# Encoder block with full and windowed attention, adaptive normalization and gated feed-forward

A Trainium2 kernel in Tile, and a series of changes to it. Each change is traced through the code, then its result is given.

Most weights arrive by DMA in `raw` tiles, are split into a high and a low `F32R` part, and are multiplied in `mm3` by three matmuls into PSUM banks, from which the Scalar and Vector engines evacuate. `form1` and `form2` call `pump` after each weight unit; `pump` runs what waits in `soon`, takes one entry of `later` and steps the first generator of `bg`, which spreads the modulation sums (`ada_mod`, `ada_gate`) and the reloads over the large products. When a generator ends, `advance` goes straight on to the next, so the ending call costs no pump of its own. SBUF pools are stacked on a left and a right side and released phase by phase, and each tag's `bufs` slots count for the whole life of its pool. Tile orders instructions by the reads and writes of each tile in the order in which the code makes them.

## The inputs

The reference program's inputs, by name, type and shape:

~~~text
x: float32 [1, 512, 2048]
c: float32 [1, 2048]
w_ada: float32 [1, 2048, 12288]
b_ada: float32 [1, 12288]
norm1_w: float32 [1, 2048]
w_in: float32 [1, 2048, 8704]
q_norm_w: float32 [1, 128]
k_norm_w: float32 [1, 128]
nat_rpb: float32 [1, 8, 15, 31]
w_oa: float32 [1, 1024, 2048]
w_ob: float32 [1, 1024, 2048]
w_out: float32 [1, 2048, 2048]
norm2_w: float32 [1, 2048]
w_ffn_gate: float32 [1, 2048, 5632]
w_ffn_up: float32 [1, 2048, 5632]
w_ffn_down: float32 [1, 5632, 2048]
final_w: float32 [2048]
~~~

## The kernel

This version passes the check below.

~~~python
import collections
import functools
import itertools
from contextlib import ExitStack
import numpy as np
import concourse.bass as bass
import concourse.tile as tile
from concourse import mybir
from concourse._compat import with_exitstack
from concourse.masks import make_identity
F32 = mybir.dt.float32
F32R = mybir.dt.float32r
AF = mybir.ActivationFunctionType
ALU = mybir.AluOpType
AX = mybir.AxisListType
P = 128
D = 2048
T = 512
NT = T // P
KT = D // P
HD = 128
GRID_W = 64
ROWS = T // GRID_W
WIN = 16
HALF = WIN // 2
DFF = 5632
FT = DFF // P
EPS = 1e-6
SCALE = HD ** -0.5
NEG = -1.0e30
QA, KA, VA, QB, KB, VB, GA, GB = 0, 1024, 1280, 1536, 2560, 3584, 4608, 6656
RPB_R, RPB_C = 2 * ROWS - 1, 2 * WIN - 1
TB_PAD = 240
TB_LEN = 945
TB_RUN = 720
def token_order(a):
    n, d = a.shape
    return np.ascontiguousarray(a.reshape(ROWS, GRID_W, d).transpose(1, 0, 2)).reshape(n, d)
def grid_order(a):
    n, d = a.shape
    return np.ascontiguousarray(a.reshape(GRID_W, ROWS, d).transpose(1, 0, 2)).reshape(n, d)
SLICES = [(0, 1), (1, 2)] + [(k, k + 2) for k in range(2, KT, 2)]
def rope_tables():
    t = np.arange(T)
    row = (t // GRID_W).astype(np.float32)
    col = (t % GRID_W).astype(np.float32)
    ax = HD // 2
    inv = (np.float32(10000.0) ** (-np.arange(0, ax, 2, dtype=np.float32) / np.float32(ax))).astype(np.float32)
    ang = np.concatenate([row[:, None] * inv[None], col[:, None] * inv[None]], axis=-1).astype(np.float32)
    cos = np.repeat(np.cos(ang).astype(np.float32), 2, axis=1)
    sin = np.repeat(np.sin(ang).astype(np.float32), 2, axis=1)
    sin[:, 0::2] *= -1.0
    both = np.concatenate([token_order(cos), token_order(sin)], axis=1)
    return np.ascontiguousarray(both.reshape(NT, P, 2 * HD).transpose(1, 0, 2)).reshape(P, NT * 2 * HD)
def window_masks():
    def block(i, b0, b1):
        m = np.full((P, (b1 - b0) * P), NEG, np.float32)
        for p in range(P):
            col = i * WIN + p // ROWS
            cs = min(max(col - HALF, 0), GRID_W - WIN)
            for kc in range((i + b0) * WIN, (i + b1) * WIN):
                if cs <= kc < cs + WIN:
                    o = (kc - (i + b0) * WIN) * ROWS
                    m[p, o:o + ROWS] = 0.0
        return m
    return np.concatenate([block(1, -1, 2), block(0, 0, 2), block(NT - 1, -1, 1)], axis=1)
@with_exitstack
def encoder_block(ctx: ExitStack, tc, xp, c, w_ada, b_ada, norm1_w, w_in, q_norm_w, k_norm_w, tb,
                  w_oa, w_ob, w_out, norm2_w, w_gate, w_up, w_down, final_w, rope, wmask, out):
    nc = tc.nc
    V, S, G = nc.vector, nc.scalar, nc.gpsimd
    const = ctx.enter_context(tc.tile_pool(name="const", bufs=1))
    small = ctx.enter_context(tc.tile_pool(name="small", bufs=4))
    ps = ctx.enter_context(tc.tile_pool(name="ps", bufs=1, space=bass.MemoryType.PSUM))
    edge = ctx.enter_context(tc.tile_pool(name="edge", bufs=1, side="right"))
    edge.tile([P, 56], F32, name="edge")
    wp = tc.alloc_tile_pool(name="wp", bufs=3, side="right")
    io = tc.alloc_tile_pool(name="io", bufs=3, side="right")
    aside = tc.alloc_tile_pool(name="aside", bufs=2, side="right")
    wbufs = {"raw": 4, "w": 3, "at": 0}
    wq = None
    taken = collections.Counter()
    def buffer(tag, shape, dt, first, name=None):
        more = {"raw": 1, "whi": 2, "wlo": 2}[tag] if wq else 0
        taken[tag] += 1
        n = taken[tag] % (first + more)
        return (wp if n < first else wq).tile(shape, dt, tag=tag, name=name or tag, bufs=first if n < first else more)
    def raw_tile(name="raw"):
        return buffer("raw", [P, 1024], F32, wbufs["raw"], name)
    def wtile(tag, at=None):
        at = wbufs["at"] if at is None else at
        return buffer(tag, [P, 1024 + 64], F32R, wbufs["w"])[:, at:at + 1024]
    dram = ctx.enter_context(tc.tile_pool(name="dram", bufs=1, space=bass.MemoryType.DRAM))
    def bank(tag):
        return ps.tile([P, 512], F32, tag=tag, name=tag, bufs={"mm": 4, "S": 2, "T": 1, "Y": 1}[tag])
    const.tile([P, 32], F32, name="left_edge")
    ident = const.tile([P, P], F32, name="ident")
    make_identity(nc, ident)
    ones = const.tile([P, P], F32, name="ones")
    V.memset(ones, 1.0)
    ones_r = const.tile([P, P], F32R, name="ones_r")
    V.tensor_copy(ones_r, ones)
    def split(hi, lo, src, eng=V):
        S.activation(hi, src, AF.Copy)
        eng.tensor_sub(lo, src, hi)
    def pair(pool, tag, width, bufs):
        return (pool.tile([P, width], F32R, tag=tag + "h", name=tag + "h", bufs=bufs),
                pool.tile([P, width], F32R, tag=tag + "l", name=tag + "l", bufs=bufs))
    def mm3(o, lh, ll, rh, rl, start, stop, **kw):
        nc.tensor.matmul(o, lh, rh, start=start, stop=False, **kw)
        nc.tensor.matmul(o, lh, rl, start=False, stop=False, **kw)
        nc.tensor.matmul(o, ll, rh, start=False, stop=stop, **kw)
    def unit(w, k0, nk, c0, ncol):
        raw = raw_tile()
        r3 = raw[:, :nk * ncol].rearrange("p (k n) -> p k n", k=nk)
        nc.sync.dma_start(r3, w[k0 * P:(k0 + nk) * P, c0:c0 + ncol].rearrange("(k p) n -> p k n", p=P))
        return raw[:, :nk * ncol], r3
    def wsplit(w, k0, nk, c0, ncol, eng=V):
        raw, _ = unit(w, k0, nk, c0, ncol)
        hi, lo = wtile("whi"), wtile("wlo")
        split(hi[:, :nk * ncol], lo[:, :nk * ncol], raw, eng)
        v = lambda t: t[:, :nk * ncol].rearrange("p (k n) -> p k n", k=nk)
        return v(hi), v(lo)
    bg = []
    later = []
    soon = []
    def pump():
        due, soon[:] = soon[:], []
        for f in due:
            f()
        if later:
            later.pop(0)()
        advance()
    def advance():
        if bg:
            try:
                next(bg[0])
            except StopIteration:
                bg.pop(0)
                advance()
    def form1(ws, c0, g, xs, banks, evac, eng=V):
        nk = 8 // g
        n = len(xs)
        for k0 in range(0, n, nk):
            m = min(nk, n - k0)
            for w, bs in zip(ws, banks):
                hi, lo = wsplit(w, k0, m, c0, g * P, eng)
                for kk in range(m):
                    xh, xl = xs[k0 + kk]
                    for j in range(g):
                        sl = slice(j * P, (j + 1) * P)
                        mm3(bs[j], hi[:, kk, sl], lo[:, kk, sl], xh, xl, k0 + kk == 0, k0 + kk == n - 1)
                pump()
        for wi, bs in enumerate(banks):
            for j in range(g):
                evac(wi, j, bs[j])
    def form2(w, c0, xs, evac, r0=0, eng=V, tiles=range(NT)):
        n = len(xs)
        banks = {i: bank("mm") for i in tiles}
        for k0 in range(0, n, 2):
            m = min(2, n - k0)
            hi, lo = wsplit(w, r0 + k0, m, c0, 512, eng)
            for kk in range(m):
                xh, xl = xs[k0 + kk]
                for i in tiles:
                    sl = slice(i * P, (i + 1) * P)
                    mm3(banks[i], xh[:, sl], xl[:, sl], hi[:, kk], lo[:, kk], k0 + kk == 0, k0 + kk == n - 1)
            pump()
        for i in tiles:
            evac(i, banks[i])
    def rsqrt_mean(ssq, n, width):
        ms = small.tile([P, 24], F32, tag="ms", name="ms")[:, :width]
        r = small.tile([P, 24], F32, tag="rr", name="rr")[:, :width]
        t = small.tile([P, 24], F32, tag="rt", name="rt")[:, :width]
        V.tensor_scalar(ms, ssq, 1.0 / n, EPS, op0=ALU.mult, op1=ALU.add)
        S.activation(t, ms, AF.Sqrt)
        V.reciprocal(r, t)
        V.tensor_mul(t, r, r)
        V.tensor_mul(t, t, ms)
        V.tensor_scalar(t, t, -0.5, 1.5, op0=ALU.mult, op1=ALU.add)
        V.tensor_mul(r, r, t)
        return r
    def square(src, acc):
        junk = io.tile([P, 512], F32, tag="io", name="junk")
        S.activation(junk, src, AF.Square, accum_out=acc)
    def row_rstd(acc):
        ssq = small.tile([P, 1], F32, tag="ssq", name="ssq")
        V.reduce_sum(ssq, acc, axis=AX.X)
        return rsqrt_mean(ssq, D, 1)
    vrow = io.tile([P, 512], F32, tag="io", name="vrow")[:112, :P]
    row = lambda ap: ap.rearrange("o (k p) -> (o k) p", p=P)
    nc.scalar.dma_start(vrow[0:16], row(c))
    nc.scalar.dma_start(vrow[16:32], row(norm1_w))
    nc.scalar.dma_start(vrow[32:48], row(norm2_w))
    nc.scalar.dma_start(vrow[48:80], row(b_ada[:, 0:2 * D]))
    nc.scalar.dma_start(vrow[80:112], row(b_ada[:, 3 * D:5 * D]))
    vps = bank("Y")
    nc.tensor.transpose(vps[:, :112], vrow, ident[:112, :112])
    vec = const.tile([P, 112], F32, name="vec")
    V.tensor_copy(vec, vps[:, :112])
    cact = const.tile([P, KT], F32, name="cact")
    S.activation(cact, vec[:, 0:16], AF.Silu)
    n1, n2 = vec[:, 16:32], vec[:, 32:48]
    b_sh1, b_sc1, b_sh2, b_sc2 = (vec[:, 48 + 16 * i:64 + 16 * i] for i in range(4))
    s1 = const.tile([P, KT], F32, name="s1")
    t1 = const.tile([P, KT], F32, name="t1")
    s2 = const.tile([P, KT], F32, name="s2")
    t2 = const.tile([P, KT], F32, name="t2")
    accp = aside
    def ada_units(cols, w, pool=None):
        nj = len(cols)
        nk = 1024 // (nj * w)
        for k0 in range(0, KT, nk):
            raw = pool.tile([P, 1024], F32, tag="raw", name="raw", bufs=5) if pool else raw_tile()
            r4 = raw.rearrange("p (k c n) -> p k c n", k=nk, c=nj)
            for j, col in enumerate(cols):
                src = w_ada[k0 * P:(k0 + nk) * P, col:col + w]
                nc.sync.dma_start(r4[:, :, j], src.rearrange("(k p) n -> p k n", p=P))
            yield [(k0 + e, raw[:, e * nj * w:(e + 1) * nj * w]) for e in range(nk)]
    def ada_acc(cols, w, bias, pool=None):
        acc = accp.tile([P, 512], F32, tag="acc", name="acc", bufs=2)[:, :len(cols) * w]
        if bias:
            G.memset(acc, 0.0)
            nc.sync.dma_start(acc[0:1, :], b_ada[:, cols[0]:cols[0] + w])
        for parts in ada_units(cols, w, pool):
            for k, part in parts:
                if k == 0 and not bias:
                    V.tensor_scalar(acc, part, cact[:, k:k + 1], None, op0=ALU.mult)
                else:
                    V.scalar_tensor_tensor(acc, part, cact[:, k:k + 1], acc, op0=ALU.mult, op1=ALU.add)
            yield None
        yield acc
    def ada_done(y, k0, n, s, b_s, nw, t, b_t):
        sl = slice(k0, k0 + n)
        V.tensor_add(s[:, sl], y[:, :n], b_s[:, sl])
        V.tensor_add(t[:, sl], y[:, n:2 * n], b_t[:, sl])
        V.scalar_tensor_tensor(s[:, sl], s[:, sl], 1.0, nw[:, sl], op0=ALU.add, op1=ALU.mult)
    def ada_mod(sh, sc, k0, n, to, pool=None):
        for acc in ada_acc((sc + k0 * P, sh + k0 * P), n * P, False, pool):
            if acc is None:
                yield
        def total():
            y = bank("Y")
            for j in range(2 * n):
                nc.tensor.matmul(y[:, j:j + 1], acc[:, j * P:(j + 1) * P], ones[:, 0:1], start=True, stop=True)
            ada_done(y, k0, n, *to)
        if pool is None:
            soon.append(total)
        else:
            with tc.high_priority():
                total()
    def ada_gate(col, q, dst):
        for acc in ada_acc((col + q * 512,), 512, True):
            if acc is None:
                yield
        hi, lo = (io.tile([P, 512], F32R, tag="io", name="ada_s") for _ in range(2))
        split(hi, lo, acc)
        def total():
            y = bank("Y")
            nc.tensor.matmul(y, ones_r, hi, start=True, stop=False)
            nc.tensor.matmul(y, ones_r, lo, start=False, stop=True)
            o = io.tile([P, 512], F32, tag="io", name="ada_o")
            V.tensor_copy(o[0:1, :], y[0:1, :])
            nc.sync.dma_start(dst[q], o[0:1, :])
        soon.append(total)
    def rows(dst, src):
        for q in range(4):
            nc.sync.dma_start(dst[:, q * 512:(q + 1) * 512], src[q].partition_broadcast(P).rearrange("p o d -> p (o d)"))
    p_h = tc.alloc_tile_pool(name="p_h", bufs=1, side="left")
    xt = [[p_h.tile([P, 512], F32, tag=f"h{4 * q + i}h", name=f"xt{i}{q}") for q in range(4)]
          for i in range(NT)]
    p_q = tc.alloc_tile_pool(name="p_q", bufs=1, side="left")
    st = lambda dt: p_q.tile([P, 512], dt, tag="st", name="st", bufs=2 * NT)
    q_acc = [st(F32) for _ in range(NT)]
    rp = p_q.tile([P, NT, 2, HD], F32, name="rp")
    p_x = tc.alloc_tile_pool(name="p_x", bufs=1, side="right")
    g_acc = [p_x.tile([P, T], F32, name=f"g_acc{j}") for j in range(12)]
    ssq = p_x.tile([P, 64], F32, name="ssqx")[:, :NT]
    for i in range(NT):
        acc = small.tile([P, 4], F32, tag="acc4", name="acc4")
        bn = small.tile([P, 2, 6], F32, tag="bn", name="bn")
        mv = small.tile([P, 2], F32, tag="mv", name="mv")
        for q in range(4):
            nc.sync.dma_start(xt[i][q], xp[i * P:(i + 1) * P, q * 512:(q + 1) * 512])
            if q < 2:
                square(xt[i][q], acc[:, q:q + 1])
            else:
                V.bn_stats(bn[:, q - 2], xt[i][q])
        V.bn_aggr(mv, bn)
        V.tensor_mul(mv[:, 0:1], mv[:, 0:1], mv[:, 0:1])
        V.tensor_add(mv[:, 0:1], mv[:, 0:1], mv[:, 1:2])
        V.tensor_scalar(acc[:, 2:3], mv[:, 0:1], 1024.0, None, op0=ALU.mult)
        V.reduce_sum(ssq[:, i:i + 1], acc[:, :3], axis=AX.X)
    xnT = [p_h.tile([P, T], F32, tag=f"h{k}l", name=f"xnT{k}") for k in range(KT)]
    turn = itertools.cycle("SST")
    def transposed(q, r):
        for i in range(NT):
            if i % 2:
                S.activation(xt[i][q], xt[i][q], AF.Copy, scale=r[:, i:i + 1])
            else:
                V.tensor_scalar(xt[i][q], xt[i][q], r[:, i:i + 1], None, op0=ALU.mult)
        for k in range(4 * q, 4 * q + 4):
            tp = bank(next(turn))
            for i in range(NT):
                nc.tensor.transpose(tp[:, i * P:(i + 1) * P], xt[i][q][:, k % 4 * P:(k % 4 + 1) * P], ident)
            S.activation(xnT[k], tp, AF.Copy)
    sg_a = [dram.tile([P, T], F32, name=f"sga{j}") for j in range(KT)]
    sg_b = [dram.tile([P, T], F32, name=f"sgb{j}") for j in range(KT)]
    kv_b = [bank("mm") for _ in range(NT)]
    slices = SLICES
    ada_to = (s1, b_sc1, n1, t1, b_sh1)
    hT = []
    def ada1(k0, k1):
        n = k1 - k0
        if n > 1:
            for _ in ada_mod(0, D, k0, n, ada_to, p_x):
                pass
            return
        parts = [pt for ps_ in ada_units((D + k0 * P, k0 * P), P, p_x) for pt in ps_]
        y = bank("Y")
        for k, part in parts:
            for j in range(2):
                nc.tensor.matmul(y[:, j:j + 1], part[:, j * P:(j + 1) * P], cact[:, k:k + 1],
                                 start=k == 0 and j == 0, stop=k == KT - 1, skip_group_check=True)
        ada_done(y, k0, 1, *ada_to)
    def features(k0, k1):
        with tc.high_priority():
            for k in range(k0, k1):
                hf = io.tile([P, T], F32, tag="io", name="hf")
                S.activation(hf, xnT[k], AF.Identity, scale=s1[:, k:k + 1], bias=t1[:, k:k + 1])
                hT.append(pair(p_h, f"h{k}", T, 1))
                split(*hT[k], hf)
    A_ENDS, B_ENDS = (0, 1, 2, 4, 8, 12, 16), (0, 2, 6, 10, 14, 16)
    GROUPS = ((QA, q_acc, A_ENDS), (GA, g_acc[:4], A_ENDS), (GA + 512, g_acc[4:8], B_ENDS), (GA + 1024, g_acc[8:], B_ENDS))
    ada1(*slices[0])
    r = rsqrt_mean(ssq, D, NT)
    for n, (k0, k1) in enumerate(slices):
        if n == 0:
            transposed(0, r)
        features(k0, k1)
        ks = range(k0, k1)
        hi, lo = wsplit(w_in, k0, len(ks), KA, 512)
        for k in ks:
            for i in range(NT):
                sl = slice(i * P, (i + 1) * P)
                nc.tensor.matmul(kv_b[i], hT[k][0][:, sl], hi[:, k - k0], start=k == 0, stop=False)
                nc.tensor.matmul(kv_b[i], hT[k][0][:, sl], lo[:, k - k0], start=False, stop=False)
        for k in ks:
            for i in range(NT):
                sl = slice(i * P, (i + 1) * P)
                nc.tensor.matmul(kv_b[i], hT[k][1][:, sl], hi[:, k - k0], start=False, stop=k == KT - 1)
        if k1 == KT:
            kv = []
            for i in range(NT):
                kv.append(st(F32))
                S.activation(kv[i], kv_b[i], AF.Copy)
        for c0, accs, ends in GROUPS:
            if k1 not in ends:
                continue
            a0 = ends[ends.index(k1) - 1]
            ws = {}
            for k in range(a0, k1, 2):
                m = min(2, k1 - k)
                hi, lo = wsplit(w_in, k, m, c0, 512)
                ws.update({k + e: (hi[:, e], lo[:, e]) for e in range(m)})
            for i, acc in enumerate(accs):
                sl = slice(i * P, (i + 1) * P)
                b = bank(next(turn))
                for k in range(a0, k1):
                    (wh, wl), (hh, hl) = ws[k], hT[k]
                    if accs is q_acc:
                        mm3(b, hh[:, sl], hl[:, sl], wh, wl, k == a0, k == k1 - 1)
                    else:
                        mm3(b, wh[:, sl], wl[:, sl], hh, hl, k == a0, k == k1 - 1)
                if a0 == 0:
                    S.activation(acc, b, AF.Copy)
                else:
                    V.tensor_add(acc, acc, b)
        if n + 1 < len(slices):
            ada1(*slices[n + 1])
        if n == 0:
            for q in range(1, 4):
                transposed(q, r)
    for j in range(12):
        nc.sync.dma_start(sg_a[j], g_acc[j])
    p_x.release()
    def keep_gate(dst):
        def evac(w, j, b):
            o = aside.tile([P, T], F32, tag="go", name="go")
            V.tensor_copy(o, b)
            nc.sync.dma_start(dst[j], o)
        return evac
    def gates(dst, base, j0, j1, eng=V):
        for j in range(j0, j1, 2):
            form1([w_in], base + j * P, 2, hT, [[bank("mm"), bank("mm")]], keep_gate(dst[j:]), eng)
    p_a = tc.alloc_tile_pool(name="p_a", bufs=1, side="right")
    nc.sync.dma_start(rp, rope.rearrange("p (i s d) -> p i s d", i=NT, s=2))
    nw = {}
    for nm, w in (("q", q_norm_w), ("k", k_norm_w)):
        nw[nm] = small.tile([P, HD], F32, tag=f"nw{nm}", name=f"nw{nm}", bufs=1)
        nc.sync.dma_start(nw[nm], w.partition_broadcast(P).rearrange("p o d -> p (o d)"))
    def head_ssq(src, nh, acc):
        for h in range(nh):
            junk = io.tile([P, 512], F32, tag="io", name="junk")[:, :HD]
            S.activation(junk, src[:, h * HD:(h + 1) * HD], AF.Square, accum_out=acc[:, h:h + 1])
    def norm_rope(src, nh, i, r, w, dst):
        n = nh * HD
        h3 = lambda a: a[:, :n].rearrange("p (h d) -> p h d", h=nh)
        bt = lambda a: a.unsqueeze(1).to_broadcast([P, nh, a.shape[1]])
        a, b, rot = (p_a.tile([P, 512], F32, tag="rt", name="rt", bufs=3) for _ in range(3))
        for h in range(nh):
            hs = slice(h * HD, (h + 1) * HD)
            V.scalar_tensor_tensor(b[:, hs], src[:, hs], r[:, h:h + 1], w, op0=ALU.mult, op1=ALU.mult)
        V.tensor_mul(h3(a), h3(b), bt(rp[:, i, 0, :]))
        for e in range(2):
            V.tensor_mul(h3(rot)[:, :, e::2], h3(b)[:, :, 1 - e::2], bt(rp[:, i, 1, e::2]))
        V.tensor_add(a[:, :n], a[:, :n], rot[:, :n])
        tp = bank("T")
        for h in range(nh):
            nc.tensor.transpose(tp[:, h * P:(h + 1) * P], a[:, h * HD:(h + 1) * HD], ident)
        hi, lo = (d.rearrange("p (h t) -> p h t", h=nh)[:, :, i * P:(i + 1) * P] for d in dst)
        split(hi, lo, h3(tp))
    kT = pair(p_a, "k", 2 * T, 1)
    def rstds(srcs, nh):
        ssq = small.tile([P, 16], F32, tag="ssq16", name="ssq16")[:, :NT * nh]
        for i, src in enumerate(srcs):
            head_ssq(src, nh, ssq[:, nh * i:nh * i + nh])
        r = rsqrt_mean(ssq, HD, NT * nh)
        return [r[:, nh * i:nh * i + nh] for i in range(NT)]
    def normed(srcs, nh, w, dst):
        rs = rstds(srcs, nh)
        for i, r in enumerate(rs):
            norm_rope(srcs[i], nh, i, r, w, dst)
            yield
    def values():
        for i in range(NT):
            v = st(F32R)
            vA.append((v[:, :256], v[:, 256:]))
            split(*vA[i], kv[i][:, 256:])
            if i % 2:
                yield
    vA = []
    q = pair(p_a, "q", 4 * T, 1)
    bg.extend([normed(kv, 2, nw["k"], kT), normed(q_acc, 4, nw["q"], q), values()])
    q1 = [st(F32) for _ in range(NT)]
    form2(w_in, QA + 512, hT, lambda i, b: S.activation(q1[i], b, AF.Copy))
    while bg or soon:
        pump()
    y_d = [dram.tile([P, T], F32, name=f"y{h}") for h in range(16)]
    def keep_y(h, yb):
        o = aside.tile([P, T], F32, tag="y", name="yo")
        S.activation(o, yb, AF.Copy)
        nc.sync.dma_start(y_d[h], o)
    def softmax(pool, src, scale, w, bufs=2):
        mx = small.tile([P, 1], F32, tag="mx", name="mx")
        V.reduce_max(mx, src, axis=AX.X)
        V.tensor_scalar(mx, mx, -scale, None, op0=ALU.mult)
        e = pool.tile([P, 512], F32, tag="e", name="e", bufs=bufs)[:, :w]
        sm = small.tile([P, 1], F32, tag="sm", name="sm")
        S.activation(e, src, AF.Exp, bias=mx, scale=scale, accum_out=sm)
        rs = small.tile([P, 1], F32, tag="rs", name="rs")
        V.reciprocal(rs, sm)
        V.tensor_scalar(e, e, rs, None, op0=ALU.mult)
        return e
    def att_a(h, q, j, kv):
        kh, kl = (t[:, kv * T:(kv + 1) * T] for t in kT)
        vs = slice(kv * HD, (kv + 1) * HD)
        pts = []
        for i in range(NT):
            if i % 2 == 0:
                pts.append(pair(p_a, "pt", 2 * T, 3))
            sl = slice(j * T + i * P, j * T + (i + 1) * P)
            sc = bank("S")
            mm3(sc, q[0][:, sl], q[1][:, sl], kh, kl, True, True)
            e = softmax(p_a, sc, SCALE, T)
            tp = bank("T")
            for k in range(NT):
                nc.tensor.transpose(tp[:, k * P:(k + 1) * P], e[:, k * P:(k + 1) * P], ident)
            hi, lo = (t.rearrange("p (k q) -> p k q", k=NT)[:, :, i % 2 * P:(i % 2 + 1) * P] for t in pts[-1])
            split(hi, lo, tp.rearrange("p (k q) -> p k q", k=NT))
        yb = bank("Y")
        for n, pt in enumerate(pts):
            ys = yb[:, n * 256:(n + 1) * 256]
            for k in range(NT):
                ks = slice(k * 256, (k + 1) * 256)
                mm3(ys, vA[k][0][:, vs], vA[k][1][:, vs], pt[0][:, ks], pt[1][:, ks], k == 0, k == NT - 1)
        keep_y(h, yb)
    for h in range(4):
        att_a(h, q, h, 0)
    q = pair(p_a, "q", 4 * T, 1)
    bg.append(normed(q1, 4, nw["q"], q))
    gates(sg_a, GA, 12, 16)
    while bg or soon:
        pump()
    for h in range(4):
        att_a(4 + h, q, h, 1)
    p_a.release()
    p_q.release()
    bg.extend(ada_mod(3 * D, 4 * D, k, 2, (s2, b_sc2, n2, t2, b_sh2)) for k in range(0, KT, 2))
    gates(sg_b, GB, 0, 8)
    p_b = tc.alloc_tile_pool(name="p_b", bufs=1, side="right")
    msk = p_b.tile([P, 7 * P], F32, name="msk")
    nc.sync.dma_start(msk, wmask)
    KR = [(0, 2), (0, 3), (1, 4), (2, 4)]
    MS = [3 * P, 0, 0, 5 * P]
    def bias_of(h):
        raw = p_b.tile([P, 768], F32, tag="braw", name="braw", bufs=1)[:, :TB_RUN]
        for cc in range(WIN):
            o = (WIN - 1 - cc) * RPB_R
            nc.sync.dma_start(raw[cc * ROWS:(cc + 1) * ROWS, :], tb[h * ROWS:(h + 1) * ROWS, o:o + TB_RUN])
        bm = p_b.tile([P, 7 * P], F32, tag="bm", name="bm", bufs=2)
        r3 = raw.rearrange("p (c r) -> p c r", r=RPB_R)
        for o, b0, nb in ((0, 0, 3), (3, 1, 2), (5, 0, 2)):
            sl = slice(o * P, (o + nb) * P)
            G.tensor_add(bm[:, sl].rearrange("p (c r) -> p c r", r=ROWS),
                         r3[:, b0 * WIN:(b0 + nb) * WIN, :ROWS],
                         msk[:, sl].rearrange("p (c r) -> p c r", r=ROWS))
        return bm
    def att_b(h, q, k, v, vs):
        bm = bias_of(h)
        pt = [t.rearrange("p (k q) -> p k q", k=NT) for t in pair(p_b, "pt", NT * T, 1)]
        for i in range(NT):
            sl = slice(i * P, (i + 1) * P)
            k0, k1 = KR[i]
            w = (k1 - k0) * P
            sc = bank("S")
            ks = slice(k0 * P, k1 * P)
            mm3(sc[:, :w], q[0][:, sl], q[1][:, sl], k[0][:, ks], k[1][:, ks], True, True)
            s = p_b.tile([P, 384], F32, tag="sb", name="sb", bufs=2)[:, :w]
            V.scalar_tensor_tensor(s, sc[:, :w], SCALE, bm[:, MS[i]:MS[i] + w], op0=ALU.mult, op1=ALU.add)
            e = softmax(p_b, s, 1.0, w, 3)
            tp = bank("T")
            for j in range(k1 - k0):
                nc.tensor.transpose(tp[:, j * P:(j + 1) * P], e[:, j * P:(j + 1) * P], ident)
            split(pt[0][:, k0:k1, sl], pt[1][:, k0:k1, sl], tp[:, :w].rearrange("p (k q) -> p k q", q=P))
        yb = bank("Y")
        qr = {0: (0, 2), 1: (0, 3), 2: (1, 4), 3: (2, 4)}
        for n, kk in enumerate((1, 2, 0, 3)):
            a, b = qr[kk]
            qs = slice(a * P, b * P)
            mm3(yb[:, qs], v[kk][0][:, vs], v[kk][1][:, vs], pt[0][:, kk, qs], pt[1][:, kk, qs],
                n == 0, n == NT - 1, skip_group_check=True)
        keep_y(8 + h, yb)
    g1_d = [dram.tile([1, 512], F32, name=f"g1d{q}") for q in range(4)]
    g2_d = [dram.tile([1, 512], F32, name=f"g2d{q}") for q in range(4)]
    for half in range(2):
        v = [pair(p_b, "v", 512, NT) for _ in range(NT)]
        form2(w_in, VB + half * 512, hT, lambda i, b: split(*v[i], b))
        for hp in range(2):
            h0 = half * 4 + hp * 2
            qk = [pair(p_b, "qk", T, 6) for _ in range(4)]
            form1([w_in], QB + h0 * HD, 2, hT, [[bank("mm"), bank("mm")]], lambda w, j, b: split(*qk[j], b))
            form1([w_in], KB + h0 * HD, 2, hT, [[bank("mm"), bank("mm")]], lambda w, j, b: split(*qk[2 + j], b))
            for j in range(2):
                att_b(h0 + j, qk[j], qk[2 + j], v, slice((hp * 2 + j) * HD, (hp * 2 + j + 1) * HD))
    bg.extend(ada_gate(2 * D, q, g1_d) for q in range(4))
    bg.extend(ada_gate(5 * D, q, g2_d) for q in range(4))
    p_b.release()
    p_y = tc.alloc_tile_pool(name="p_y", bufs=1, side="right", reuse_waits="tile")
    yT = [pair(p_y, f"y{k}", T, 1) for k in range(KT)]
    def attended(h):
        yr = raw_tile("yr")[:, :T]
        nc.sync.dma_start(yr, y_d[h])
        split(*yT[h], yr)
    later.extend(functools.partial(attended, h) for h in range(KT))
    gates(sg_b, GB, 8, KT)
    p_h.release()
    gpool = tc.alloc_tile_pool(name="gpool", bufs=1, side="left")
    gate = gpool.tile([P, D], F32, name="gate1")
    accp = gpool
    p_m = tc.alloc_tile_pool(name="p_m", bufs=1, side="left")
    mT = [pair(p_m, f"m{k}", T, 1) for k in range(KT)]
    def gated(src, dst):
        def evac(w, j, b):
            g = io.tile([P, T], F32, tag="io", name="g")
            nc.sync.dma_start(g, src[j])
            S.activation(g, g, AF.Sigmoid)
            o = p_y.tile([P, T], F32, tag="o", name="o", bufs=4)
            V.tensor_mul(o, g, b)
            dst.append(o)
        return evac
    for j in range(0, KT, 2):
        ma, mb = [], []
        form1([w_oa], j * P, 2, yT[:8], [[bank("mm"), bank("mm")]], gated(sg_a[j:], ma))
        form1([w_ob], j * P, 2, yT[8:], [[bank("mm"), bank("mm")]], gated(sg_b[j:], mb))
        for e in range(2):
            V.tensor_add(ma[e], ma[e], mb[e])
            split(*mT[j + e], ma[e])
    p_y.release()
    aside.release()
    wq = tc.alloc_tile_pool(name="wq", bufs=1, side="right", reuse_waits="tile")
    x2_d = dram.tile([P, NT, D], F32, name="x2d")
    p_r = tc.alloc_tile_pool(name="p_r", bufs=1, side="right", reuse_waits="tile")
    x2 = [p_r.tile([P, D], F32, tag=f"x{i}", name=f"x{i}") for i in range(NT)]
    sq2 = [small.tile([P, 4], F32, tag=f"sq{i}", name=f"sq{i}", bufs=1) for i in range(NT)]
    n3 = [p_r.tile([P, 512], F32, tag=f"n{i}", name=f"n{i}") for i in range(NT)]
    def load_x(i):
        if i == 0:
            rows(gate, g1_d)
        nc.sync.dma_start(x2[i], xp[i * P:(i + 1) * P, :])
    later.append(lambda: None)
    later.extend(functools.partial(load_x, i) for i in range(NT))
    def residual(cc, g, ssq, eng, keep=None):
        cs = slice(cc * 512, (cc + 1) * 512)
        def evac(i, b):
            o = io.tile([P, 512], F32, tag="io", name="ro")
            V.tensor_mul(o, b, g[:, cs])
            eng.tensor_add(x2[i][:, cs], x2[i][:, cs], o)
            if ssq:
                square(x2[i][:, cs], ssq[i][:, cc:cc + 1])
            if keep is not None:
                nc.sync.dma_start(keep[:, i, cs], x2[i][:, cs])
        return evac
    for cc in range(3):
        form2(w_out, cc * 512, mT, residual(cc, gate, sq2, G, x2_d))
    for pr in ((0, 1), (2, 3)):
        form2(w_out, 3 * 512, mT, lambda i, b: residual(3, gate, sq2, V if i % 2 else G, x2_d)(i, b), tiles=pr)
        for i in pr:
            r = row_rstd(sq2[i])
            lo3, hi1 = x2[i][:, :1536], x2[i][:, 1536:]
            if i % 2:
                S.activation(n3[i], hi1, AF.Copy, scale=r)
                S.activation(lo3, lo3, AF.Copy, scale=r)
            else:
                V.tensor_scalar(lo3, lo3, r, None, op0=ALU.mult)
                V.tensor_scalar(n3[i], hi1, r, None, op0=ALU.mult)
    while bg or soon:
        pump()
    p_m.release()
    gpool.release()
    ORDER = (1, 2, 3, 5, 6, 7, 4)
    HALVES = ((1,), (2, 3), (5, 6), (7, 4)), ((1,), (2, 4), (5, 6), (7, 3))
    BANK = {1: "mm", 2: "mm", 3: "mm", 5: "mm", 6: "S", 7: "S", 4: "Y"}
    def form_pool(name, side):
        return tc.alloc_tile_pool(name=name, bufs=1, side=side, reuse_waits="tile")
    def half(t, n=2):
        return t.rearrange("p (a q n) -> p a q n", q=2, n=256) if n == 2 else t.rearrange("p (q n) -> p q n", q=2)
    def split7(parts, tiles, kinds):
        d = {}
        for (src, views), (hi, lo), rs in zip(parts, tiles, kinds):
            split(hi, lo, src)
            for r, v in zip(rs, views):
                d[r] = (v(hi), v(lo))
        return d
    def wforms(w, k0, c0):
        rt = []
        for a in range(2):
            raw, r3 = unit(w, k0 + 2 * a, 2, c0, 512)
            rt.append((raw, r3[:, :, :256], r3[:, :, 256:]))
        (_, b11, b12), (r1, b21, b22) = rt
        ta = wq.tile([P, 1024], F32, tag="ta", name="ta", bufs=2)
        tb = wq.tile([P, 1024], F32, tag="tb", name="tb", bufs=1)
        t1, t2_ = (half(ta)[:, a] for a in range(2))
        t3, t4 = (half(tb)[:, a] for a in range(2))
        V.tensor_sub(t1, b12, b11)
        V.tensor_sub(t2_, b22, t1)
        V.tensor_sub(t3, b22, b12)
        V.tensor_sub(t4, t2_, b21)
        hl = [[wtile(t) for t in ("whi", "wlo")] for _ in range(4)]
        col = lambda e: lambda t: t.rearrange("p (q n) -> p q n", q=2)[:, :, e * 256:(e + 1) * 256]
        blk = lambda e: lambda t: half(t)[:, e]
        g0 = [t[:, :512].rearrange("p (q n) -> p q n", q=2) for t in hl[0]]
        return split7(((b11, (lambda t: t,)), (r1, (col(0), col(1))), (ta, (blk(0), blk(1))), (tb, (blk(0), blk(1)))),
                      [g0] + hl[1:], HALVES[0])
    def xforms(pool, e, o, full=False):
        sa = wq.tile([P, 1024], F32, tag="ta", name="sa", bufs=2)
        sb = wq.tile([P, 1024], F32, tag="tb", name="sb", bufs=1)
        a11, a21 = e[:, :512], e[:, 512:]
        a12, a22 = o[:, :512], o[:, 512:]
        V.tensor_add(sa[:, :512], a21, a22)
        V.tensor_sub(sa[:, 512:], sa[:, :512], a11)
        G.tensor_sub(sb[:, :512], a11, a21)
        G.tensor_sub(sb[:, 512:], a12, sa[:, 512:])
        tl = [[pool.tile([P, 512 if n == 0 else 1024], F32R, tag=f"x{n}{t}", name=f"x{n}{t}") for t in "hl"]
              for n in range(4)]
        blk = lambda n: lambda t: t[:, n * 512:(n + 1) * 512].rearrange("p (q n) -> p q n", q=2)
        d = {}
        if full:
            h21 = [wtile(t, 0)[:, :512] for t in ("whi", "wlo")]
            split(*tl[0], a11)
            split(*h21, a21)
            split(*tl[1], o)
            d["21"] = tuple(blk(0)(t) for t in h21)
            for n, rs in ((0, (1,)), (1, (2, 4))):
                for j, r in enumerate(rs):
                    d[r] = tuple(blk(j)(t) for t in tl[n])
            d.update(split7(((sa, (blk(0), blk(1))), (sb, (blk(0), blk(1)))), tl[2:], HALVES[1][2:]))
            return d
        return split7(((a11, (blk(0),)), (o, (blk(0), blk(1))), (sa, (blk(0), blk(1))), (sb, (blk(0), blk(1)))),
                      tl, HALVES[1])
    def group7(wsrc, xs, order, dst):
        bk = {r: bank(BANK[r]) for r in ORDER}
        for n, s in enumerate(order):
            w = wsrc(s)
            for r in ORDER:
                (wh, wl), (xh, xl) = w[r], xs[s][r]
                for q in range(2):
                    for c in range(2):
                        o = bk[r][:, c * 256:(c + 1) * 256]
                        cs = slice(c * P, (c + 1) * P)
                        first, last = n == 0 and q == 0 and c == 0, n == len(order) - 1 and q == 1
                        mm3(o, wh[:, q, cs], wl[:, q, cs], xh[:, q], xl[:, q], first, last, skip_group_check=True)
        p = {r: b.rearrange("p (c n) -> p c n", c=2) for r, b in bk.items()}
        (d11, d12), (d21, d22) = dst
        with tc.high_priority():
            p1 = io.tile([P, 512], F32, tag="io", name="p1").rearrange("p (c n) -> p c n", c=2)
            S.activation(p1, p[1], AF.Copy)
            V.tensor_add(d11, p[2], p1)
            V.tensor_add(d21, p[6], p1)
            V.tensor_add(d12, p[5], d21)
            V.tensor_add(d12, p[3], d12)
            V.tensor_add(d21, p[7], d21)
            V.tensor_add(d22, p[5], d21)
            V.tensor_sub(d21, d21, p[4])
    wbufs["at"] = 16
    SU = KT // 4
    FU = FT // 4
    f_x = [form_pool(f"f{n}", "left") for n in range(3)]
    turn = itertools.cycle("SST")
    def h2_unit(s):
        eo = [raw_tile("eo") for _ in range(2)]
        for a in range(2):
            for q in range(2):
                k = 4 * s + 2 * a + q
                tp = bank(next(turn) if s < 2 else "T")
                for i in range(NT):
                    src = n3[i][:, (k - 12) * P:(k - 11) * P] if k >= 12 else x2[i][:, k * P:(k + 1) * P]
                    nc.tensor.transpose(tp[:, i * P:(i + 1) * P], src, ident)
                S.activation(half(eo[a])[:, :, q], tp.rearrange("p (t n) -> p t n", t=2), AF.Identity,
                             scale=s2[:, k:k + 1], bias=t2[:, k:k + 1])
        return eo
    hx = {}
    ff_d = [dram.tile([P, 2048], F32, name=f"ffd{n}") for n in range(FU)]
    w0 = [wsplit(w_gate, 2 * e, 2, 0, 512) for e in range(2)]
    eo = {0: h2_unit(0)}
    banks = [bank("mm") for _ in range(4)]
    f3 = None
    for s in range(SU):
        hx[s] = xforms(f_x[s] if s < 3 else f3, *eo[s], full=True)
        if s + 1 < SU:
            eo[s + 1] = h2_unit(s + 1)
            if s + 1 == SU - 1:
                p_r.release()
                f3 = form_pool("f3", "right")
        for e in range(2):
            hi, lo = w0[e] if s == 0 else wsplit(w_gate, 4 * s + 2 * e, 2, 0, 512)
            for q in range(2):
                for f in range(4):
                    fs = slice(f * P, (f + 1) * P)
                    for t in range(2):
                        xh, xl = hx[s][((1, 2), ("21", 4))[t][e]]
                        first, last = (s, e, q, t) == (0, 0, 0, 0), (s, e, q) == (SU - 1, 1, 1)
                        mm3(banks[f][:, t * 256:(t + 1) * 256], hi[:, q, fs], lo[:, q, fs], xh[:, q], xl[:, q],
                            first, last, skip_group_check=True)
    c_p = form_pool("c", "right")
    def c_tile():
        c = c_p.tile([P, 2048], F32, tag="c", name="c", bufs=3)
        return c, c.rearrange("p (a t q n) -> p a t q n", a=2, t=2, q=2)
    for n in range(FU):
        cs = []
        for w in (w_gate, w_up):
            c, v = c_tile()
            cs.append(c)
            if n == 0 and w is w_gate:
                for f in range(4):
                    S.activation(v[:, f // 2, :, f % 2], banks[f].rearrange("p (t n) -> p t n", t=2), AF.Silu)
                continue
            dst = (v[:, 0, 0], v[:, 1, 0]), (v[:, 0, 1], v[:, 1, 1])
            group7(lambda s: wforms(w, 4 * s, n * 512), hx, range(SU), dst)
            if w is w_gate:
                S.activation(c, c, AF.Silu)
        for a in range(2):
            sl = slice(a * 1024, (a + 1) * 1024)
            V.tensor_mul(cs[1][:, sl], cs[1][:, sl], cs[0][:, sl])
        (nc.sync if n < FU - 1 else nc.scalar).dma_start(ff_d[n], cs[1])
    c_p.release()
    f3.release()
    for p in f_x[::-1]:
        p.release()
    wbufs["at"] = 0
    def reload(i):
        if i == 0:
            x2[:] = [p_c.tile([P, D], F32, name=f"xr{i}") for i in range(NT)]
            rows(g2, g2_d)
        nc.sync.dma_start(x2[i], x2_d[:, i])
    p_c = form_pool("p_c", "right")
    g2 = p_c.tile([P, D], F32, name="g2")
    later.append(lambda: None)
    later.extend(functools.partial(reload, i) for i in range(NT))
    p_fl = form_pool("p_fl", "left")
    p_f = form_pool("p_f", "left")
    class Tokens:
        def __init__(self, t):
            self.t = t
        def __getitem__(self, ix):
            t, c = divmod(ix[1].start // P, 2)
            return self.t[:, t, c * P:(c + 1) * P]
    class FF:
        def __init__(self, pool, u0, n):
            self.pool, self.u0, self.n, self.pairs = pool, u0, n, {}
        def __len__(self):
            return 4 * self.n
        def __getitem__(self, k):
            j, q = divmod(k, 2)
            if j not in self.pairs:
                n, a = divmod(j, 2)
                raw = raw_tile("ffr")
                nc.sync.dma_start(raw, ff_d[self.u0 + n][:, a * 1024:(a + 1) * 1024])
                hl = [self.pool.tile([P, 1024], F32R, tag=f"f{j}{t}", name=f"f{j}{t}") for t in "hl"]
                split(*hl, raw)
                self.pairs[j] = hl
            return tuple(Tokens(half(t)[:, :, q]) for t in self.pairs[j])
    for u0 in (0, 5):
        xs = FF(p_f, u0, 5)
        for cc in range(4):
            form2(w_down, cc * 512, xs, lambda i, b: residual(cc, g2, None, G)(i, b), r0=4 * u0)
    xs = FF(p_fl, 10, 1)
    xs = [xs[k] for k in range(4)]
    p_f.release()
    f0 = 40
    sq3 = [small.tile([P, 4], F32, tag=f"sq{i}", name=f"sq3{i}", bufs=1) for i in range(NT)]
    p_l = form_pool("p_l", "left")
    fw = p_l.tile([P, D], F32, name="fw")
    nc.sync.dma_start(fw, final_w.partition_broadcast(P))
    wl = []
    for cc in range(4):
        hi, lo = pair(p_l, f"w{cc}", 4 * 512, 1)
        for k in range(0, 4, 2):
            raw, _ = unit(w_down, f0 + k, 2, cc * 512, 512)
            sl = slice(k * 512, (k + 2) * 512)
            split(hi[:, sl], lo[:, sl], raw)
        wl.append((hi, lo))
    for i in range(NT):
        sl = slice(i * P, (i + 1) * P)
        for cc in range(4):
            b = bank("mm")
            hi, lo = wl[cc]
            for k in range(4):
                ks = slice(k * 512, (k + 1) * 512)
                mm3(b, xs[k][0][:, sl], xs[k][1][:, sl], hi[:, ks], lo[:, ks], k == 0, k == 3)
            residual(cc, g2, sq3, V)(i, b)
        r = row_rstd(sq3[i])
        for cc in range(4):
            cs = slice(cc * 512, (cc + 1) * 512)
            V.scalar_tensor_tensor(x2[i][:, cs], x2[i][:, cs], r, fw[:, cs], op0=ALU.mult, op1=ALU.mult)
            nc.sync.dma_start(out[i * P:(i + 1) * P, cs], x2[i][:, cs])
    p_l.release()
    p_fl.release()
    p_c.release()
    wq.release()
    io.release()
    wp.release()
def kernel(x, c, w_ada, b_ada, norm1_w, w_in, q_norm_w, k_norm_w, nat_rpb, w_oa, w_ob, w_out, norm2_w,
           w_ffn_gate, w_ffn_up, w_ffn_down, final_w):
    import concourse.bacc as bacc
    from concourse.bass_utils import run_bass_kernel_spmd
    f = np.ascontiguousarray
    nh = nat_rpb.shape[1]
    flat = np.asarray(nat_rpb)[0].transpose(0, 2, 1).reshape(nh, -1)
    tb = np.zeros((nh, ROWS, TB_LEN), nat_rpb.dtype)
    for r in range(ROWS):
        tb[:, r, TB_PAD - 7 + r:TB_PAD - 7 + r + RPB_R * RPB_C] = flat
    tb = tb.reshape(nh * ROWS, TB_LEN)
    arrays = {
        "xp": token_order(np.asarray(x)[0]), "c": f(c), "w_ada": f(w_ada[0]), "b_ada": f(b_ada),
        "norm1_w": f(norm1_w), "w_in": f(w_in[0]), "q_norm_w": f(q_norm_w), "k_norm_w": f(k_norm_w), "tb": tb,
        "w_oa": f(w_oa[0]), "w_ob": f(w_ob[0]), "w_out": f(w_out[0]), "norm2_w": f(norm2_w),
        "w_gate": f(w_ffn_gate[0]), "w_up": f(w_ffn_up[0]), "w_down": f(w_ffn_down[0]), "final_w": f(final_w),
        "rope": rope_tables(), "wmask": window_masks(),
    }
    nc = bacc.Bacc("TRN2", target_bir_lowering=False, num_devices=1, dynamic_dma_scratch_size=1024)
    aps = {n: nc.dram_tensor(f"in_{n}", a.shape, mybir.dt.from_np(a.dtype), kind="ExternalInput").ap()
           for n, a in arrays.items()}
    out = nc.dram_tensor("out_0", (T, D), F32, kind="ExternalOutput").ap()
    with tile.TileContext(nc) as tc:
        encoder_block(tc, **aps, out=out)
    r = run_bass_kernel_spmd(nc, [{f"in_{n}": a for n, a in arrays.items()}], core_ids=[0])
    return grid_order(np.asarray(r.results[0]["out_0"]))[None]
~~~

## The check

Each version is built for the chip and then run in the instruction-level simulator with its race detector on. The run must end, and the outputs must be finite and agree with the reference within bounds. A version can fail by a data race (a PSUM bank conflict among them), a semaphore race, a deadlock, NaN or inf, wrong values, a read of memory that it has not written, or a refusal by the build. The simulator fills memory that was never written with NaN and refuses most reads of bytes that still belong to an earlier tile. Tile gives a tile its slot at its first write; tiles of one tag take their slots in the order in which the code first writes them, while other ready work may be reordered; a deadlock over slots is found when the kernel is built.

## Change 1, to the kernel above

~~~diff
--- before.py
+++ after.py
@@ -1,7 +1,7 @@
 import collections
 import functools
 import itertools
-from contextlib import ExitStack
+from contextlib import ExitStack, nullcontext
 import numpy as np
 import concourse.bass as bass
 import concourse.tile as tile
@@ -123,21 +123,15 @@
         return v(hi), v(lo)
     bg = []
     later = []
-    soon = []
     def pump():
-        due, soon[:] = soon[:], []
-        for f in due:
-            f()
         if later:
             later.pop(0)()
-        advance()
-    def advance():
         if bg:
             try:
                 next(bg[0])
             except StopIteration:
                 bg.pop(0)
-                advance()
+                pump()
     def form1(ws, c0, g, xs, banks, evac, eng=V):
         nk = 8 // g
         n = len(xs)
@@ -239,30 +233,28 @@
         for acc in ada_acc((sc + k0 * P, sh + k0 * P), n * P, False, pool):
             if acc is None:
                 yield
-        def total():
+        if pool is None:
+            yield
+        with tc.high_priority() if pool else nullcontext():
             y = bank("Y")
             for j in range(2 * n):
                 nc.tensor.matmul(y[:, j:j + 1], acc[:, j * P:(j + 1) * P], ones[:, 0:1], start=True, stop=True)
             ada_done(y, k0, n, *to)
-        if pool is None:
-            soon.append(total)
-        else:
-            with tc.high_priority():
-                total()
+        yield
     def ada_gate(col, q, dst):
         for acc in ada_acc((col + q * 512,), 512, True):
             if acc is None:
                 yield
         hi, lo = (io.tile([P, 512], F32R, tag="io", name="ada_s") for _ in range(2))
         split(hi, lo, acc)
-        def total():
-            y = bank("Y")
-            nc.tensor.matmul(y, ones_r, hi, start=True, stop=False)
-            nc.tensor.matmul(y, ones_r, lo, start=False, stop=True)
-            o = io.tile([P, 512], F32, tag="io", name="ada_o")
-            V.tensor_copy(o[0:1, :], y[0:1, :])
-            nc.sync.dma_start(dst[q], o[0:1, :])
-        soon.append(total)
+        yield
+        y = bank("Y")
+        nc.tensor.matmul(y, ones_r, hi, start=True, stop=False)
+        nc.tensor.matmul(y, ones_r, lo, start=False, stop=True)
+        o = io.tile([P, 512], F32, tag="io", name="ada_o")
+        V.tensor_copy(o[0:1, :], y[0:1, :])
+        nc.sync.dma_start(dst[q], o[0:1, :])
+        yield
     def rows(dst, src):
         for q in range(4):
             nc.sync.dma_start(dst[:, q * 512:(q + 1) * 512], src[q].partition_broadcast(P).rearrange("p o d -> p (o d)"))
@@ -444,7 +436,7 @@
     bg.extend([normed(kv, 2, nw["k"], kT), normed(q_acc, 4, nw["q"], q), values()])
     q1 = [st(F32) for _ in range(NT)]
     form2(w_in, QA + 512, hT, lambda i, b: S.activation(q1[i], b, AF.Copy))
-    while bg or soon:
+    while bg:
         pump()
     y_d = [dram.tile([P, T], F32, name=f"y{h}") for h in range(16)]
     def keep_y(h, yb):
@@ -490,7 +482,7 @@
     q = pair(p_a, "q", 4 * T, 1)
     bg.append(normed(q1, 4, nw["q"], q))
     gates(sg_a, GA, 12, 16)
-    while bg or soon:
+    while bg:
         pump()
     for h in range(4):
         att_a(4 + h, q, h, 1)
@@ -558,11 +550,14 @@
     p_b.release()
     p_y = tc.alloc_tile_pool(name="p_y", bufs=1, side="right", reuse_waits="tile")
     yT = [pair(p_y, f"y{k}", T, 1) for k in range(KT)]
-    def attended(h):
-        yr = raw_tile("yr")[:, :T]
-        nc.sync.dma_start(yr, y_d[h])
-        split(*yT[h], yr)
-    later.extend(functools.partial(attended, h) for h in range(KT))
+    def attended():
+        for h in range(KT):
+            yr = raw_tile("yr")[:, :T]
+            nc.sync.dma_start(yr, y_d[h])
+            split(*yT[h], yr)
+            if h % 2:
+                yield
+    bg.insert(0, attended())
     gates(sg_b, GB, 8, KT)
     p_h.release()
     gpool = tc.alloc_tile_pool(name="gpool", bufs=1, side="left")
@@ -624,7 +619,7 @@
             else:
                 V.tensor_scalar(lo3, lo3, r, None, op0=ALU.mult)
                 V.tensor_scalar(n3[i], hi1, r, None, op0=ALU.mult)
-    while bg or soon:
+    while bg:
         pump()
     p_m.release()
     gpool.release()
~~~

The `soon` list is removed, `ada_mod` and `ada_gate` yield around their closing matmuls instead, and `attended` becomes a generator at the front of `bg`. Two things are to be checked: whether every `yT` pair is written before the `w_oa` and `w_ob` calls of `form1` read it, and whether all four rows of `g1_d` are written before `load_x(0)` reads them into `gate`.

`attended()` yields after each odd `h`, so eight pumps cover 16 heads. It stands first in `bg` during `gates(sg_b, GB, 8, KT)`, which pumps 16 times. All `yT` pairs are written in the first eight, before `w_oa` and `w_ob` begin. This place holds.

Count pumps from the `bg.extend` of `ada_mod`. `gates(sg_b, GB, 0, 8)` gives 16 and the two `half` passes 24 each: 64. An `ada_mod` now takes ten pumps, so six have finished and the seventh has made four steps. `attended` takes 65 to 72, the seventh 73 to 78, the eighth 79 to 88. Each `ada_gate` takes ten and stores in its tenth: `g1_d[0]` in pump 98, `g1_d[1]` in 108, `g1_d[2]` in 118, `g1_d[3]` in 128.

`w_oa` and `w_ob` use 81 to 112. Pump 113 takes `lambda: None` and pump 114 takes `load_x(0)`, whose `rows(gate, g1_d)` reads all four rows. The reads of `g1_d[2]` and `g1_d[3]` precede their writes in code order, so nothing makes them wait; they fetch NaN.

Verdict: it produces NaN or inf.

Result: the version produced NaN or inf.

~~~text
NonfiniteError: g1d2_4704 has 65536 nan elements, 100%
~~~

## Change 2, to the kernel above

~~~diff
--- before.py
+++ after.py
@@ -255,14 +255,14 @@
                 yield
         hi, lo = (io.tile([P, 512], F32R, tag="io", name="ada_s") for _ in range(2))
         split(hi, lo, acc)
-        def total():
-            y = bank("Y")
-            nc.tensor.matmul(y, ones_r, hi, start=True, stop=False)
-            nc.tensor.matmul(y, ones_r, lo, start=False, stop=True)
-            o = io.tile([P, 512], F32, tag="io", name="ada_o")
-            V.tensor_copy(o[0:1, :], y[0:1, :])
-            nc.sync.dma_start(dst[q], o[0:1, :])
-        soon.append(total)
+        yield
+        y = bank("Y")
+        nc.tensor.matmul(y, ones_r, hi, start=True, stop=False)
+        nc.tensor.matmul(y, ones_r, lo, start=False, stop=True)
+        o = io.tile([P, 512], F32, tag="io", name="ada_o")
+        V.tensor_copy(o[0:1, :], y[0:1, :])
+        nc.sync.dma_start(dst[q], o[0:1, :])
+        yield
     def rows(dst, src):
         for q in range(4):
             nc.sync.dma_start(dst[:, q * 512:(q + 1) * 512], src[q].partition_broadcast(P).rearrange("p o d -> p (o d)"))
~~~

In `ada_gate`, the closing matmuls and store move from a `total` function queued on `soon` into the generator, with a `yield` before and after. Two things are to be checked: whether all four rows of `g1_d` are written before `load_x(0)` reads them, and whether the `io` slots suffice while `hi` and `lo` are held across the first `yield`.

Count pumps from the `bg.extend` of `ada_mod`. Eight `ada_mod` generators of eight pumps use 64, exactly the 16 of `gates(sg_b, GB, 0, 8)` and 24 for each `half`. The first `ada_gate` starts in pump 65. Each takes ten: eight units, one step that ends after the split, one that ends after the store. The rows of `g1_d` are stored in pumps 74, 84, 94 and 104. `later` yields `lambda: None` in pump 113 and `load_x(0)` in 114, so all four writes precede the read. The eighth `ada_gate` ends in 145, before the last `w_out` pump, 152.

`io` has three slots; `hi` and `lo` hold two from pumps 73, 83 and so on to 143, each time until the next pump. The tag's other users there, `g`, `ro` and `junk`, are written by an `evac`, which runs after a form's last pump. The forms have four, two or eight pumps, so that is after an even pump, never between 73 and 74 or 83 and 84. `o` takes the third slot, and the two matmuls free `hi` and `lo`. The first two `acc` tiles of `ada_gate`, from `aside`, are last read in pump 83, ahead of `aside.release()`.

Verdict: it passes the check.

Result: the version passed the check.

## Change 3, to the kernel above

~~~diff
--- before.py
+++ after.py
@@ -624,7 +624,7 @@
             else:
                 V.tensor_scalar(lo3, lo3, r, None, op0=ALU.mult)
                 V.tensor_scalar(n3[i], hi1, r, None, op0=ALU.mult)
-    while bg or soon:
+    while bg:
         pump()
     p_m.release()
     gpool.release()
@@ -648,8 +648,8 @@
             raw, r3 = unit(w, k0 + 2 * a, 2, c0, 512)
             rt.append((raw, r3[:, :, :256], r3[:, :, 256:]))
         (_, b11, b12), (r1, b21, b22) = rt
-        ta = wq.tile([P, 1024], F32, tag="ta", name="ta", bufs=2)
-        tb = wq.tile([P, 1024], F32, tag="tb", name="tb", bufs=1)
+        ta = wp.tile([P, 1024], F32, tag="ta", name="ta", bufs=2)
+        tb = wp.tile([P, 1024], F32, tag="tb", name="tb", bufs=1)
         t1, t2_ = (half(ta)[:, a] for a in range(2))
         t3, t4 = (half(tb)[:, a] for a in range(2))
         V.tensor_sub(t1, b12, b11)
@@ -663,8 +663,8 @@
         return split7(((b11, (lambda t: t,)), (r1, (col(0), col(1))), (ta, (blk(0), blk(1))), (tb, (blk(0), blk(1)))),
                       [g0] + hl[1:], HALVES[0])
     def xforms(pool, e, o, full=False):
-        sa = wq.tile([P, 1024], F32, tag="ta", name="sa", bufs=2)
-        sb = wq.tile([P, 1024], F32, tag="tb", name="sb", bufs=1)
+        sa = wp.tile([P, 1024], F32, tag="ta", name="sa", bufs=2)
+        sb = wp.tile([P, 1024], F32, tag="tb", name="sb", bufs=1)
         a11, a21 = e[:, :512], e[:, 512:]
         a12, a22 = o[:, :512], o[:, 512:]
         V.tensor_add(sa[:, :512], a21, a22)
~~~

The drain loop before `p_m.release()` tests only `bg`, and the `ta` and `tb` tiles of `wforms` and `xforms` come from `wp` instead of `wq`. Two things are to be checked: whether SBUF holds all pools live with `wp` in every phase once it includes `ta` and `tb`, and whether no `total` is still needed from `soon` when `bg` becomes empty.

`ta` asks for two slots of 4 KiB and `tb` for one, 12 KiB together. `wp` opens near the start and is released last, so it carries these slots through every phase: 53.5 KiB where it held 41.5. With `p_h` at 64, `p_b` at 78.5, `io` at 6 and `aside` at 12, the attention phase still fits at 214 KiB plus the small pools.

When `p_m` opens, `wp` holds 53.5, `io` 6, `aside` 12, `p_y` 72 (32 halves of 2 KiB and four `o` tiles) and `gpool` 12 (`gate` 8, two `acc` tiles 4). `const`, `small` and `edge` add over 6, which makes more than 161.5 KiB. `p_m` needs 32 tiles of 2 KiB, 64. The sum passes 225 KiB against the 224 KiB that the Trainium skill's page "SBUF — State Buffer" gives.

The drain loop closes well: counted from the `bg.extend` of `ada_mod`, the last `ada_gate` ends in pump 129, its `total` runs in pump 130, and `w_out` pumps on to 152, so `soon` is empty there. The refusal comes from `p_m` alone.

Verdict: the build refuses it.

Result: the version was refused by the build.

~~~text
ValueError: Not enough space for pool "p_m" with 64 kb per partition, max_allocated=0 in MemoryType.SB. There was 61.25 kb per partition left
  Pool allocated at kernel.py:571
  line 876, in kernel: encoder_block(tc, **aps, out=out)
~~~

## Change 4, on top of change 2

~~~diff
--- before.py
+++ after.py
@@ -1,7 +1,7 @@
 import collections
 import functools
 import itertools
-from contextlib import ExitStack
+from contextlib import ExitStack, nullcontext
 import numpy as np
 import concourse.bass as bass
 import concourse.tile as tile
@@ -76,7 +76,6 @@
     edge.tile([P, 56], F32, name="edge")
     wp = tc.alloc_tile_pool(name="wp", bufs=3, side="right")
     io = tc.alloc_tile_pool(name="io", bufs=3, side="right")
-    aside = tc.alloc_tile_pool(name="aside", bufs=2, side="right")
     wbufs = {"raw": 4, "w": 3, "at": 0}
     wq = None
     taken = collections.Counter()
@@ -123,21 +122,15 @@
         return v(hi), v(lo)
     bg = []
     later = []
-    soon = []
     def pump():
-        due, soon[:] = soon[:], []
-        for f in due:
-            f()
         if later:
             later.pop(0)()
-        advance()
-    def advance():
         if bg:
             try:
                 next(bg[0])
             except StopIteration:
                 bg.pop(0)
-                advance()
+                pump()
     def form1(ws, c0, g, xs, banks, evac, eng=V):
         nk = 8 // g
         n = len(xs)
@@ -206,7 +199,7 @@
     t1 = const.tile([P, KT], F32, name="t1")
     s2 = const.tile([P, KT], F32, name="s2")
     t2 = const.tile([P, KT], F32, name="t2")
-    accp = aside
+    accp = io
     def ada_units(cols, w, pool=None):
         nj = len(cols)
         nk = 1024 // (nj * w)
@@ -239,16 +232,14 @@
         for acc in ada_acc((sc + k0 * P, sh + k0 * P), n * P, False, pool):
             if acc is None:
                 yield
-        def total():
+        if pool is None:
+            yield
+        with tc.high_priority() if pool else nullcontext():
             y = bank("Y")
             for j in range(2 * n):
                 nc.tensor.matmul(y[:, j:j + 1], acc[:, j * P:(j + 1) * P], ones[:, 0:1], start=True, stop=True)
             ada_done(y, k0, n, *to)
-        if pool is None:
-            soon.append(total)
-        else:
-            with tc.high_priority():
-                total()
+        yield
     def ada_gate(col, q, dst):
         for acc in ada_acc((col + q * 512,), 512, True):
             if acc is None:
@@ -386,7 +377,7 @@
     p_x.release()
     def keep_gate(dst):
         def evac(w, j, b):
-            o = aside.tile([P, T], F32, tag="go", name="go")
+            o = io.tile([P, T], F32, tag="go", name="go", bufs=2)
             V.tensor_copy(o, b)
             nc.sync.dma_start(dst[j], o)
         return evac
@@ -444,11 +435,11 @@
     bg.extend([normed(kv, 2, nw["k"], kT), normed(q_acc, 4, nw["q"], q), values()])
     q1 = [st(F32) for _ in range(NT)]
     form2(w_in, QA + 512, hT, lambda i, b: S.activation(q1[i], b, AF.Copy))
-    while bg or soon:
+    while bg:
         pump()
     y_d = [dram.tile([P, T], F32, name=f"y{h}") for h in range(16)]
     def keep_y(h, yb):
-        o = aside.tile([P, T], F32, tag="y", name="yo")
+        o = io.tile([P, T], F32, tag="y", name="yo", bufs=2)
         S.activation(o, yb, AF.Copy)
         nc.sync.dma_start(y_d[h], o)
     def softmax(pool, src, scale, w, bufs=2):
@@ -490,7 +481,7 @@
     q = pair(p_a, "q", 4 * T, 1)
     bg.append(normed(q1, 4, nw["q"], q))
     gates(sg_a, GA, 12, 16)
-    while bg or soon:
+    while bg:
         pump()
     for h in range(4):
         att_a(4 + h, q, h, 1)
@@ -558,11 +549,14 @@
     p_b.release()
     p_y = tc.alloc_tile_pool(name="p_y", bufs=1, side="right", reuse_waits="tile")
     yT = [pair(p_y, f"y{k}", T, 1) for k in range(KT)]
-    def attended(h):
-        yr = raw_tile("yr")[:, :T]
-        nc.sync.dma_start(yr, y_d[h])
-        split(*yT[h], yr)
-    later.extend(functools.partial(attended, h) for h in range(KT))
+    def attended():
+        for h in range(KT):
+            yr = raw_tile("yr")[:, :T]
+            nc.sync.dma_start(yr, y_d[h])
+            split(*yT[h], yr)
+            if h % 2:
+                yield
+    bg.insert(0, attended())
     gates(sg_b, GB, 8, KT)
     p_h.release()
     gpool = tc.alloc_tile_pool(name="gpool", bufs=1, side="left")
@@ -587,7 +581,6 @@
             V.tensor_add(ma[e], ma[e], mb[e])
             split(*mT[j + e], ma[e])
     p_y.release()
-    aside.release()
     wq = tc.alloc_tile_pool(name="wq", bufs=1, side="right", reuse_waits="tile")
     x2_d = dram.tile([P, NT, D], F32, name="x2d")
     p_r = tc.alloc_tile_pool(name="p_r", bufs=1, side="right", reuse_waits="tile")
@@ -624,7 +617,7 @@
             else:
                 V.tensor_scalar(lo3, lo3, r, None, op0=ALU.mult)
                 V.tensor_scalar(n3[i], hi1, r, None, op0=ALU.mult)
-    while bg or soon:
+    while bg:
         pump()
     p_m.release()
     gpool.release()
~~~

The `aside` pool is dropped, its `acc`, `go` and `y` tiles move to `io`, `soon` gives way to yields, and `attended` becomes a generator at the front of `bg`. Two things are to be checked: whether all four rows of `g1_d` are written before `load_x(0)` reads them, and whether SBUF holds the later pools while `io` keeps the added slots.

Pumps counted from the `bg.extend` of `ada_mod`, 64 pass before `attended` enters `bg`. An `ada_mod` now takes ten, so the seventh has made four steps. `attended` takes 65 to 72, the seventh `ada_mod` 73 to 78, the eighth 79 to 88. Each `ada_gate` takes ten and stores in its tenth: pumps 98, 108, 118 and 128. `load_x(0)` runs in pump 114, so `g1_d[2]` and `g1_d[3]` are read before they are written. That is a fault of values, seen only in a run.

`io` now holds its three `io` slots and two each of `acc`, `go` and `y`, nine of 2 KiB, 18 KiB. Until `aside.release()` in the version it starts from, the sum is equal, because `aside` held those 12 KiB. Afterwards they stay.

When `c_p` opens, `wp` has 41.5 KiB, `io` 18, `wq` 33 and `f0`, `f1`, `f2` and `f3` 112: 204.5. `c` needs three tiles of 8 KiB, 24, which makes 228.5 before `const` and `small`, against 224 KiB per partition. The build refuses `c`, and nothing runs that could read `g1_d`.

Verdict: the build refuses it.

Result: the version was refused by the build.

~~~text
ValueError: Not enough space for pool "c" with 24 kb per partition, max_allocated=0 in MemoryType.SB. There was 12.25 kb per partition left
  Pool allocated at kernel.py:628
  line 869, in kernel: encoder_block(tc, **aps, out=out)
~~~

## Change 5, to the kernel above

~~~diff
--- before.py
+++ after.py
@@ -490,7 +490,7 @@
     q = pair(p_a, "q", 4 * T, 1)
     bg.append(normed(q1, 4, nw["q"], q))
     gates(sg_a, GA, 12, 16)
-    while bg or soon:
+    while bg:
         pump()
     for h in range(4):
         att_a(4 + h, q, h, 1)
@@ -558,11 +558,14 @@
     p_b.release()
     p_y = tc.alloc_tile_pool(name="p_y", bufs=1, side="right", reuse_waits="tile")
     yT = [pair(p_y, f"y{k}", T, 1) for k in range(KT)]
-    def attended(h):
-        yr = raw_tile("yr")[:, :T]
-        nc.sync.dma_start(yr, y_d[h])
-        split(*yT[h], yr)
-    later.extend(functools.partial(attended, h) for h in range(KT))
+    def attended():
+        for h in range(KT):
+            yr = raw_tile("yr")[:, :T]
+            nc.sync.dma_start(yr, y_d[h])
+            split(*yT[h], yr)
+            if h % 2:
+                yield
+    bg.insert(0, attended())
     gates(sg_b, GB, 8, KT)
     p_h.release()
     gpool = tc.alloc_tile_pool(name="gpool", bufs=1, side="left")
~~~

The drain loop after `gates(sg_a, GA, 12, 16)` tests only `bg`, and `attended` becomes a generator inserted at the front of `bg`, loading two heads per step. Two things are to be checked: whether all four rows of `g1_d` are written before `load_x(0)` reads them, and whether every `yT` pair is written before `form1` reads it for `w_oa` and `w_ob`.

Count pumps from the `bg.extend` of `ada_mod`. Eight `ada_mod` generators of eight pumps fill the 64 up to the insertion of `attended()`, which takes 65 to 72. In pump 73 `attended` ends, `advance` goes on to the eighth `ada_mod`, which ends and queues its `total`, and the first `ada_gate` makes its first step. The next three start in 81, 89 and 97; the fourth ends in 105, and its `total` stores `g1_d[3]` in 106. `lambda: None` is taken in 113 and `load_x(0)` in 114, so four writes precede the read.

`attended` writes two `yT` pairs per pump, 16 in eight pumps, from `y_d` tiles that `keep_y` stored earlier. `gates(sg_b, GB, 8, KT)` pumps 65 to 80, so the last pair is written in pump 72 and `form1` for `w_oa` starts after pump 80.

The shortened loop finds `bg` empty: `normed(q1, 4, nw["q"], q)` ends in the fifth of the eight pumps of `gates(sg_a, GA, 12, 16)`. `soon` is filled by `ada_gate` and by `ada_mod` without a pool, and neither has started, so `soon` is empty there. Pool sizes are unchanged.

Verdict: it passes the check.

Result: the version passed the check.
